# A change to a kernel

A Trainium2 kernel in raw Bass. Each change is traced through the code before it is run; then its result is given, and at the end why.

## The inputs

From the reference program:

~~~python
D_MODEL = 1024
BATCH = 1
SEQ = 512
DEPTH = 1
GRID_W = 64
D_A = D_MODEL
A_BLOCKS = 16
A_BW = D_A // A_BLOCKS
CONV_W = 4
RG_C = 8.0
N_HEADS = 16
HEAD_DIM = 64
D_B = N_HEADS * HEAD_DIM
WIN_R = 8
WIN_C = 16
IN_SPLITS = (D_A, D_A, D_B, D_B, D_B, D_B, D_MODEL, D_MODEL)
IN_COLS = sum(IN_SPLITS)
EPS = 1e-6
DEPTH_2 = 2
HEAD_DIM_2 = 128
N_MEM_TOK = 256
MEM_HEADS = 4
MEM_W = MEM_HEADS * HEAD_DIM_2
A_GROUPS = ((128, 1), (512, 4), (2048, 16))
N_A_GROUPS = len(A_GROUPS)
A_HEADS = 8
A_W = A_HEADS * HEAD_DIM_2
B_Q_HEADS = 8
B_KV_HEADS = 2
B_GROUP = B_Q_HEADS // B_KV_HEADS
B_W = B_Q_HEADS * HEAD_DIM_2
B_KV_W = B_KV_HEADS * HEAD_DIM_2
MIX_W = A_W
BRANCH_W = MIX_W + MEM_W
IN_A = 3 * N_A_GROUPS * A_W + MEM_W + BRANCH_W
IN_B = B_W + 2 * B_KV_W + MEM_W + BRANCH_W
ROPE_THETA = 500000.0
ROT_DIM_A = HEAD_DIM_2 // 4
AXIAL_THETA = 10000.0
Q_BLOCK = 128
N_A = (DEPTH_2 + 1) // 2
N_B = DEPTH_2 // 2
_drawn_inputs = setup_inputs
def setup_inputs(seed=0):
    out = dict(first_inputs(seed))
    for name, value in second_inputs(seed + 1).items():
        if name != "x":
            out[name + "_2"] = value
    return out
def setup_inputs(seed=0):
    import zlib
    import numpy as np
    out = dict(_drawn_inputs(seed))
    spreads = {}
    factors = {'g_pre': 3.185,
     'b_r_f': 8.0,
     'b_i_f': 8.0,
     'b_r_b': 8.0,
     'b_i_b': 8.0,
     'rpb': 8.0,
     'norm_g_2': 8.0,
     'mem_norm_g_2': 8.0,
     'mem_qn_g_2': 8.0,
     'mem_kn_g_2': 8.0,
     'qn_a_2': 8.0,
     'kn_a_2': 8.0,
     'qn_b_2': 8.0,
     'kn_b_2': 8.0}
    for name, (base, spread) in spreads.items():
        noise = np.random.default_rng([zlib.crc32(name.encode()), seed]).standard_normal(out[name].shape)
        drawn = base * np.exp(spread * noise) if base else spread * noise
        out[name] = __import__('jax').numpy.asarray(drawn.astype(out[name].dtype))
    for name, factor in factors.items():
        out[name] = (out[name] * factor).astype(out[name].dtype)
    return out
~~~

## The kernel

This version passes the check below. Parts that the changes do not touch are left out, as marked.

~~~python
from contextlib import ExitStack
import numpy as np
import concourse.bass as bass
from concourse import mybir
F32 = mybir.dt.float32
F32R = mybir.dt.float32r
ALU = mybir.AluOpType
ACT = mybir.ActivationFunctionType
AX_X = mybir.AxisListType.X
P = 128
SEQ = 512
D = 1024
KT = D // P
GRID_W, ROWS = 64, 8
# ... lines 15 to 23 left out
HD = 128
MEM_HEADS = 4
MEM_W = MEM_HEADS * HD
A_GROUPS = 3
A_HEADS = 8
B_HEADS = 8
B_KV = 2
BRANCH = D + MEM_W
YT = BRANCH // P
HALF = YT // 2
# ... lines 34 to 44 left out
        self.n, self.base, self.per = n, dict(base), per
    def number(self, c, k, i):
        per = self.per.get(c, 0)
        return self.base[c] + k + (i * per if per else 0)
# ... lines 49 to 55 left out
class Chain:
    def __init__(self, eng, sem, per):
        self.eng, self.sem, self.per, self.base, self.k = eng, sem, per, 0, 0
    def begin(self, number):
        self.base, self.k = number * self.per, 0
    def at(self, number, k):
        self.base, self.k = number * self.per, k
# ... lines 63 to 65 left out
    def link(self, ins):
        self.step(ins)
        self.eng.wait_ge(self.sem, self.base + self.k)
    def end(self):
        assert self.k == self.per, (self.k, self.per)
def need(eng, sem, value):
    if not isinstance(value, int) or value > 0:
        eng.wait_ge(sem, value)
class Strip:
    def __init__(self, kind, w, col, acts, g, b, n=SEQ, par=0, sub=0, k0=0, kn=KT, qk=None, rp=None, sil=None, v=None,
                 q1=None, t=None, x=None):
        self.kind, self.w, self.col, self.acts, self.g, self.b, self.n = kind, w, col, acts, g, b, n
        self.par, self.sub, self.k0, self.kn = par, sub, k0, kn
        self.qk, self.rp, self.sil, self.v, self.q1, self.t, self.x = qk, rp, sil, v, q1, t, x
        self.first, self.last = k0 == 0, True
        self.prev = None
        self.middle = []
class Unit:
    def __init__(self, kind, lag, par, sub, u, pt0, pt1, o, first, last, yprev, ready, idx=0, mu=0, t=0):
        self.kind, self.lag, self.par, self.sub, self.u, self.pt0, self.pt1 = kind, lag, par, sub, u, pt0, pt1
        self.o, self.first, self.last, self.idx, self.mu, self.t = o, first, last, idx, mu, t
        self.yprev = yprev
        self.ready = ready
        self.groups, self.width = {"n": (4, 256), "a": (1, 768), "b": (2, 512), "m": (4, 256)}[kind]
def two_block_kernel(nc, xT, memT, vecs, w_c, w_in, gate_w, rpb, mask1, w_pa, w_pb, w_o, w_mem_kv, w_in_a,
                     w_in_b, w_out, mask_a, rope_a, rope_b, ident_d, out):
    ctx = ExitStack()
    with ctx:
# ... lines 94 to 104 left out
        mod = sb("mod", [P, 24])
# ... lines 106 to 111 left out
        ones = sb("ones", [P, P])
        eps = sb("eps", [P, 1])
        sq = sb("sq", [P, SEQ])
        acc = sb("acc", [P, SEQ])
# ... lines 116 to 121 left out
        eb = sb("eb", [P, SEQ])
# ... lines 123 to 135 left out
        mod_acc = sb("mod_acc", [P, 3 * D], F32, start)
# ... lines 137 to 166 left out
        x2 = sb("x2", [P, KT, SEQ])
# ... lines 168 to 195 left out
        ps_s = psum("ps_s", 1024)
        ps_t = psum("ps_t", 1024)
        ps_o = psum("ps_o", 512)
# ... lines 199 to 206 left out
        pool_setup, setup, setup_act, mod_steps, mod_done, kv_out, kv_in = (sem(x) for x in (
# ... lines 208 to 210 left out
        fsquared, facc, fsummed, flogged, frstd, fscaled, fnormed, h_hi_ready, h_lo_ready = (sem(x) for x in (
# ... lines 212 to 215 left out
        transposed, t_out0, t_out1, o_ready = (sem(x) for x in ("transposed", "t_out0", "t_out1", "o_ready"))
# ... lines 217 to 228 left out
        def vcol(name, k, n=1):
            at = VEC[name][0] + k
            return vec[:, at:at + n] if isinstance(at, int) else vec[:, bass.ds(at, n)]
        def col_of(t, k):
            return t[:, k:k + 1] if isinstance(k, int) else t[:, bass.ds(k, 1)]
        def tile_of(t, k):
            return t[:, k, :] if isinstance(k, int) else t[:, bass.ds(k, 1), :].rearrange("p a m -> p (a m)")
# ... lines 236 to 244 left out
        def step_block1():
            ticks = []
            for s in range(2):
                lag, g, w = s == 0, 6 * s, rows(w_in)
# ... lines 249 to 251 left out
                prev = dict(lag=lag, par=1 - s, t=s - 1)
                cur = dict(lag=False, par=s, t=s)
                ticks += [
# ... lines 255 to 259 left out
                    (Strip("xa", w, tile2(0, s), H, g + 3, g + 3, par=s, t=s),
                     [("values", units[1]), ("turn_v1", dict(cur, pt0=3 * s, pt1=3 * s, v=s)),
                      ("gates", dict(prev, d=1)), ("out_b", dict(prev, y=2 * (s - 1))), ("decay", prev)]),
                    (Strip("silu", w, tile2(5 * D, s), H, g + 4, g + 4, par=0, sil=2 * s),
                     [("conv", cur), ("root", prev), ("bias", dict(cur, head=0))]),
                    (Strip("silu", w, tile2(D, s), H, g + 5, g + 5, par=1 + s, sil=2 * s + 1),
                     [("out_a", dict(prev, y=2 * (s - 1) + 1)), ("bias", dict(cur, head=1))]),
                ]
            return ticks
# ... lines 269 to 271 left out
                    (Strip("pa", rows(w_pa), tile1(0), (ya_hi, ya_lo), 1, 1, t=0, sil=0), []),
                    (Strip("sigmoid", w, tile1(7 * D), H, 2, 2, par=1, sil=1), []),
                    (Strip("pb", rows(w_pb), tile1(0), (yb_hi, yb_lo), 3, 3, t=0, sil=1), [])]
        def step_mem(layer):
# ... lines 276 to 282 stand in the diff
            return ticks
        def step_a():
            ticks, w = [], rows(w_in_a)
            for s in range(2):
                lag = s == 0
                units = [Unit("a", lag, 1 - s, a, 4 * (s - 1) + a, 7 * (s - 1) + 3 + a, 4 * (s - 1) + a, s - 1, a == 0,
                              a == 3, yprev=s - 1, ready=6 * s, mu=4 * (s - 1) + a) for a in range(4)]
                strips = []
                for part in range(3):
                    for grp in range(A_GROUPS):
                        col = tile2((part * A_GROUPS + grp) * D, s)
                        g, n = 10 * s + len(strips), part * A_GROUPS + grp
                        if part < 2:
                            dst = (("qa", s, grp), ("ka", grp))[part]
                            gain = (("gq", grp), ("kn_a", grp))[part]
                            strips.append(Strip("head", w, col, H, g, g, par=dst, sub=gain, qk=6 * s + n,
# ... lines 299 to 301 left out
                strips.append(Strip("silu", w, tile2(3 * A_GROUPS * D + MEM_W, s), H, 10 * s + 9, 10 * s + 9, par=s,
                                    sil=s))
                hooks = [[] for _ in strips]
# ... lines 305 to 313 left out
        def step_mem_heads(layer, w, q0, gate0):
            w, last = rows(w), MEM_HEADS - 1
# ... lines 316 to 320 left out
            for n, (kind, m) in enumerate(order):
                strips[kind, m] = Strip("head", w, col(q0 + m * P), H, n, n, par=("qm", m % 2), sub=("gq", 4 + layer),
                                        qk=m) if kind == "q" else \
# ... lines 324 to 340 left out
        def step_out(layer, kind):
            w = rows(w_out[layer])
            ticks = [(Strip(kind, w, tile2(0, s), (y_hi, y_lo), 2 * half + s, s, par=s, x=s, k0=half * HALF, kn=HALF),
# ... lines 344 to 347 left out
        def step_b_kv():
            ticks = []
# ... lines 350 to 359 left out
        def step_b():
            ticks, w, gate0 = [], rows(w_in_b), D + 2 * B_KV * P + MEM_W
# ... lines 362 to 364 left out
            for s in range(2):
                q = Strip("head", w, tile1(s * KT // B_KV * P), H, 2 * s, 2 * s, par=("qb", s), sub=("gq", 3), qk=s,
                          rp=s)
                g = Strip("silu", w, tile1(gate0 + s * KT // B_KV * P), H, 2 * s + 1, 2 * s + 1, par=s, sil=s)
                older = s - 2
                q.middle = [("values", unit(older, 0))]
                g.middle = [("values", unit(older, 1)),
                            ("out_y", dict(lag=True, par=s, y=older, head=(s * KT // B_KV, -1)))]
                ticks += [(q, [("turn", unit(older, 1)), ("scores", unit(s - 1, 0))]),
                          (g, [("turn", unit(s - 1, 0)), ("scores", unit(s - 1, 1))])]
            return ticks
        phases = {}
        before = None
        def add(name, n, per, ticks, peel_last=False):
            nonlocal counts, before
# ... lines 380 to 388 stand in the diff
                peel_last=layer > 0)
        add("block1", KT // 2, dict(g=12, b=12, sil=4, u=4, mu=4, pt0=6, pt1=6, v=2, y=4, t=2, q1=4), step_block1())
        counts["t"] = 0
        add("merge", KT, dict(g=4, b=4, sgm=2, y=1, t=1), step_merge())
        add("x1", KT // 2, dict(g=2, b=2, x=2), [(Strip("x1", rows(w_o), tile2(0, s), (m_hi, m_lo), s, s, par=s, x=s),
                                                  []) for s in range(2)], peel_last=True)
        add("a", A_HEADS // 2, dict(g=20, b=20, qk=12, rp=12, sil=2, u=8, mu=8, pt0=14, pt1=8, v=6, y=2), step_a())
        mem_per = dict(g=8, b=8, qk=4, sil=4, u=4, pt0=4, pt1=4, y=4)
        add("a_mem", 1, mem_per, step_mem_heads(0, w_in_a, 3 * A_GROUPS * D, 3 * A_GROUPS * D + MEM_W + D))
        add("a_out", KT // 2, dict(g=4, b=2, x=2), step_out(0, "x_add"))
        add("b_kv", 1, dict(g=4, b=4, qk=2, rp=2, pt0=2, v=2), step_b_kv())
        add("b", B_HEADS // B_KV, dict(g=4, b=4, qk=2, rp=2, sil=2, u=4, pt0=4, pt1=4, y=2), step_b())
        add("b_mem", 1, mem_per, step_mem_heads(1, w_in_b, D + 2 * B_KV * P, D + 2 * B_KV * P + MEM_W + D))
        add("b_out", KT // 2, dict(g=4, b=2, x=2), step_out(1, "x_last"), peel_last=True)
        O_SHIFT = phases["a"].base["y"] - KT
# ... lines 404 to 435 left out
        def run(eng, ph, do_strip, do_hook):
            def step(i, late=True, tail=False, final=False):
                def do(hooks):
                    for name, what in hooks:
                        lag = what["lag"] if isinstance(what, dict) else what.lag
# ... lines 441 to 469 left out
        def head_gain(st):
            return gq[:, st.sub[1]:st.sub[1] + 1] if st.sub[0] == "gq" else vcol(*st.sub)
        def fold(st):
            return 32 if st.par[0] in ("qa", "ka") else 64
        def y_slot(ph, what, i):
            if "head" in what:
                return what["head"][0] + what["head"][1] + i
            return what["slot"] + what["base"] if "slot" in what else \
                ph.number("y", what["y"], i) - ph.base["y"] + what["base"]
# ... lines 479 to 484 stand in the diff
        def _(sp):
            sp.dma_start(vec[:, :], vecs).then_inc(const_in, 16)
            sp.dma_start(ident[:, :], ident_d).then_inc(const_in, 16)
# ... lines 488 to 497 left out
            for name in ("mem0", "mem1", "block1", "merge", "x1", "a", "a_mem", "a_out"):
                run(sp, phases[name], load_strip, hook)
            sp.wait_ge(head_ready, phases["b_kv"].base["rp"])
# ... lines 501 to 504 left out
            for k in range(KT):
                sp.wait_ge(x_tile, phases["b_out"].base["x"] + k + 1)
                sp.dma_start(out[k * P:(k + 1) * P, :], x2[:, k, :]).then_inc(stored, 16)
            sp.wait_ge(stored, 16 * KT)
        @block.tensor
        def _(pe):
            def feature_sum(n_sum, squares, n):
                pe.wait_ge(facc, squares)
                pe.matmul(ps_n[:, 0:n], ones[:, :], acc[:, 0:n], start=True, stop=True).then_inc(fsummed, 1)
            def sum_head(ph, st, i):
                pe_n = ph.number("qk", st.qk, i)
                need(pe, squared, pe_n + 1)
                pe.matmul(ps_n[:, 0:st.n], ones[:, :], sq[:, 0:st.n], start=True, stop=True).then_inc(summed, 1)
            def strip(ph, st, i, final, middle):
# ... lines 519 to 525 left out
                if st.k0 > 0 and isinstance(i, int) and i == 0:
                    pe.wait_ge(y_lo_ready, ph.base["y"])
                for k in range(st.kn):
# ... lines 529 to 538 left out
                    mm = pe.matmul(o, w_hi[s][:, k, :], hi[:, at, :], start=False, stop=end, skip_group_check=True)
                mm.then_inc(strip_done, 1)
            def scores(ph, un, i):
                need(pe, exped, ph.number("u", un.u, i))
                if un.kind == "n":
# ... lines 544 to 546 left out
                    for t in range(4):
                        mm = pe.matmul(ps_s[:, 256 * t:256 * t + 256], q1[un.par][r, P * t:P * t + P],
                                       k1[un.par][r, P * t:P * t + 256], start=True, stop=True)
                elif un.kind == "a":
# ... lines 551 to 553 left out
                    for g in (1, 2):
                        mm = pe.matmul(ps_s[:, SEQ + P * (g - 1):SEQ + P * g], q2[un.par][g][:, own], k2[g][:, own],
                                       start=True, stop=True)
                elif un.kind == "b":
                    need(pe, head_ready, ph.number("rp", un.ready, i))
                    for n in range(2):
                        t = 2 * un.sub + n
                        mm = pe.matmul(ps_s[:, SEQ * n:SEQ * n + SEQ], qb2[un.par][:, P * t:P * t + P],
                                       kb2[un.idx][:, :], start=True, stop=True)
                else:
                    need(pe, normed, ph.number("qk", un.ready, i))
                    for t in range(4):
                        mm = pe.matmul(ps_s[:, 256 * t:256 * t + 256], qb2[un.par][:, P * t:P * t + P],
                                       km[:, un.idx, un.u, :], start=True, stop=True)
                mm.then_inc(scored, 1)
# ... lines 569 to 575 left out
            def values(ph, un, i):
# ... lines 577 to 580 left out
                if un.kind == "n":
                    r = slice(64 * un.sub, 64 * un.sub + 64)
                    for t in range(4):
                        for c in range(2):
                            mm = pe.matmul(ps_o[r, P * t:P * t + P], v1[un.par][:, t + c, r],
                                           pt_sb[:, 256 * t + P * c:256 * t + P * c + P], start=(c == 0),
                                           stop=(c == 1))
                elif un.kind == "a":
                    own = ps_o[:, P * un.sub:P * un.sub + P]
                    for c in range(6):
                        v = v2[0][:, c, :] if c < 4 else v2[c - 3][:, un.sub, :]
                        mm = pe.matmul(own, v, pt_sb[:, P * c:P * c + P], start=(c == 0), stop=(c == 5))
                elif un.kind == "b":
                    pt = pt_sb[:, :].rearrange("p (t c q) -> p t c q", t=2, c=4)
                    for c in range(4):
                        mm = pe.matmul(ps_o[:, 256 * un.sub:256 * un.sub + 256], vb2[un.idx][:, c, :], pt[:, :, c, :],
                                       start=(c == 0), stop=(c == 3))
                else:
                    pt = pt_sb[:, :].rearrange("p (t c q) -> p t c q", t=4, c=2)
                    for c in range(2):
                        mm = pe.matmul(ps_o[:, :], vm[:, un.idx, c, P * un.u:P * un.u + P], pt[:, :, c, :],
                                       start=(c == 0), stop=(c == 1))
                if un.last:
                    mm.then_inc(o_ready, 1)
# ... lines 605 to 612 left out
            def hook(ph, name, what, i):
# ... lines 614 to 625 left out
                elif name == "gates":
# ... lines 627 to 630 left out
                    for n in range(2):
                        mm = pe.matmul(ps_s[:, SEQ * n:SEQ * n + SEQ], gw[par][:, 2 * d + n, :], xc[par][:, :],
                                       start=True, stop=True)
                    mm.then_inc(rg_gates, 1)
            first_split = {phases[name]: first for name, first in (("mem0", 0), ("mem1", 8), ("block1", 16), ("a", 24),
                                                                   ("b_kv", 32))}
            pe.wait_ge(const_in, 32)
            pe.wait_ge(pool_setup, 1)
            feature_sum(0, 8, N_MEM)
            run(pe, phases["mem0"], strip, hook)
            feature_sum(1, 16, SEQ)
# ... lines 642 to 649 stand in the diff
            run(pe, phases["merge"], strip, hook)
            pe.wait_ge(y_lo_ready, phases["x1"].base["y"])
            run(pe, phases["x1"], strip, hook)
            feature_sum(2, 24, SEQ)
# ... lines 654 to 657 left out
            pe.wait_ge(y_lo_ready, phases["a_out"].base["y"] - MEM_HEADS)
            run(pe, phases["a_out"], strip, hook)
# ... lines 660 to 662 left out
            pe.wait_ge(y_lo_ready, phases["b_out"].base["y"] - MEM_HEADS)
            run(pe, phases["b_out"], strip, hook)
        @block.scalar
        def _(act):
            act.preload_act_table_set("natural_log_exp_and_others")
            def split_weights(g, s, half):
# ... lines 669 to 677 stand in the diff
                               scale=1.0 / D).then_inc(flogged, 1)
                act.wait_ge(flogged, n + 1)
                act.activation(dst[:, 0:width], sq[:, 0:width], ACT.Exp, scale=-0.5).then_inc(frstd, 1)
                act.wait_ge(frstd, n + 1)
            def split_h(first, dst, width):
                for k in range(KT):
                    act.wait_ge(fnormed, first + k + 1)
                    act.activation(dst[:, k, :], TMP[k % 2][:, 0:width], ACT.Copy).then_inc(h_hi_ready, 1)
# ... lines 686 to 690 left out
            act.activation(setup_e[:, 0:8], vcol("c", 0, 8), ACT.Exp, scale=-1.0).then_inc(setup_act, 1)
            act.wait_ge(setup, SETUP_ABS)
            act.activation(lam_t[:, 1, :], lam_t[:, 1, :], ACT.Exp, scale=-1.0).then_inc(setup_act, 1)
            def evacuate(ph, st, i):
                src = ps_out[ph.parity("b", st.b)][:, 0:st.n]
                if st.kind in ("pa", "pb"):
                    return
                if st.kind not in ("x1", "x_add", "x_last"):
                    need(act, strip_done, ph.number("g", st.g + 1, i))
                if st.kind == "q1":
                    act.activation(grid(q1[st.par][:, :])[:, :, ::-1, :], grid(src), ACT.Copy, scale=0.125).then_inc(qk1_ready, 1)
                elif st.kind == "k1":
                    act.activation(k1[st.par][:, 64:64 + SEQ], src, ACT.Copy).then_inc(qk1_ready, 1)
                    load_tile(ph, st, i)
                elif st.kind == "v1":
                    act.activation(vt1[:, 64:64 + SEQ], src, ACT.Copy).then_inc(vt_ready, 1)
                elif st.kind == "value":
                    dst = (vt_mem if st.n < SEQ else vt2)[ph.parity("v", st.v)]
                    act.activation(dst[:, 0:st.n], src, ACT.Copy).then_inc(vt_ready, 1)
                elif st.kind == "xa":
                    need(act, conv_ready, ph.number("t", st.t, i))
                    act.activation(xa[:, 2:2 + SEQ].rearrange("p (r c) -> p c r", r=ROWS),
                                   src.rearrange("p (c r) -> p c r", r=ROWS), ACT.Copy).then_inc(xa_ready, 1)
                elif st.kind == "silu":
                    need(act, silu_ready, ph.number("sil", st.sil, i))
                    if ph is phases["block1"]:
                        act.activation(eb[:, :], src, ACT.Tanh, scale=0.5).then_inc(silu_exp, 1)
                    else:
                        act.activation(eb[:, :], src, ACT.Exp, scale=-1.0).then_inc(silu_exp, 1)
                elif st.kind == "sigmoid":
                    need(act, (merge_a, merge_b)[st.par], ph.number("t", 0, i))
                    act.activation(sz[st.par][:, :], src, ACT.Tanh, scale=0.5).then_inc(gate_tanh, 1)
                elif st.kind == "head":
                    need(act, normed, ph.number("qk", st.qk, i))
                    act.activation(sq[:, 0:st.n], src, ACT.Square).then_inc(squared, 1)
                elif st.kind == "x1":
# ... lines 727 to 737 stand in the diff
                for r in range(ROWS):
                    src = bass.AP(tensor=rpb.tensor, offset=t * (15 * 2 * 47) + (ROWS - 1 - r) * 2 * 47,
                                  ap=[[1, 16], [47, 2 * ROWS], [1, 32]])
                    act.dma_start(brow[par][r:P:ROWS, :, :], src).then_inc(brow_in[par], 16)
                need(act, rg_gates, 2 * ph.number("t", st.par - 1, i))
                for b in range(2):
                    r = slice(64 * b, 64 * b + 64)
                    at = 2 * t + b
                    src = gate_w[at:at + 1] if isinstance(at, int) else gate_w[bass.ds(at, 1)]
                    act.dma_start(gw[par][r, :, r], src.rearrange("a i g j -> (a i) g j")).then_inc(gw_in[par], 16)
            def load_x(x, par, i):
# ... lines 749 to 751 left out
                src = xT[at:at + P, :] if isinstance(at, int) else xT[bass.ds(at, P), :]
                act.dma_start(xr[par][:, :], src).then_inc(xr_in[par], 16)
            def scale_head(ph, st, i):
                n = ph.number("qk", st.qk + 1, i)
                need(act, summed, n)
                act.activation(sq[:, 0:st.n], ps_n[:, 0:st.n], ACT.Ln, bias=eps[:, :],
                               scale=1.0 / HD).then_inc(logged, 1)
                need(act, logged, n)
                act.activation(sq[:, 0:st.n], sq[:, 0:st.n], ACT.Exp, scale=-0.5).then_inc(rstd_ready, 1)
            def strip(ph, st, i, final, middle):
# ... lines 762 to 770 stand in the diff
                for g in range(un.groups):
                    r = slice(un.width * g, un.width * g + un.width)
                    e = act.activation(p_sb[:, r], src[:, r], ACT.Exp, bias=nmx[:, g:g + 1], scale=1.0,
                                       accum_out=rs[:, g:g + 1])
# ... lines 775 to 779 left out
            def hook(ph, name, what, i):
                if name == "scores":
                    exps(ph, what, i)
                elif name == "turn":
                    need(act, transposed, ph.number("pt0", what.pt0 + 1, i))
                    act.activation(pt_sb[:, 0:512], ps_t[:, 0:512], ACT.Copy).then_inc(t_out0, 1)
                elif name in ("turn_v1", "turn_v2", "turn_vm"):
# ... lines 787 to 789 left out
                    elif name == "turn_v2":
                        dst, n = what["dst"][:, :, :], 512
                    else:
                        at = (2 * i + what["s"]) * P
# ... lines 794 to 801 stand in the diff
                    at = (at + 2) * P
                    src = w_c[at:at + P, :] if isinstance(at, int) else w_c[bass.ds(at, P), :]
                    act.dma_start(wc_rows[par][:, :], src).then_inc(wc_in[par], 16)
                elif name == "gates":
# ... lines 806 to 809 left out
                    for j in range(2):
                        e = act.activation(t_ri[:, d, j, :], ps_s[:, SEQ * j:SEQ * j + SEQ], ACT.Tanh,
# ... lines 812 to 847 left out
            act.wait_ge(normed, phases["block1"].base["qk"])
            act.wait_ge(t_out0, phases["block1"].base["pt0"])
# ... lines 850 to 863 left out
            act.wait_ge(strip_done, phases["x1"].base["g"])
# ... lines 865 to 867 left out
            act.wait_ge(strip_done, phases["a"].base["g"])
# ... lines 869 to 886 left out
        def _(pool):
# ... lines 888 to 918 left out
            def hook(ph, name, what, i):
# ... lines 920 to 929 left out
                elif name == "out_b":
                    at = ph.number("t", what["t"], i)
                    split_y(ph, what["y"], i, tile_of(yb_lo, at), tile_of(yb_hi, at))
                elif name == "out_a":
                    at = ph.number("t", what["t"], i)
                    split_y(ph, what["y"], i, tile_of(ya_lo, at), tile_of(ya_hi, at))
                elif name == "out_y":
                    at = y_slot(ph, what, i)
                    split_y(ph, what["y"], i, tile_of(y_lo, at), tile_of(y_hi, at))
            split_weights(0, 0)
            split_weights(1, 1)
            split_h(0, mem_lo, mem_hi, N_MEM)
# ... lines 942 to 948 stand in the diff
                pool.memset(k1[s][:, 64 + SEQ:], 0.0)
                pool.memset(gw[s][:, :, :], 0.0)
            pool.memset(vt1[:, 0:64], 0.0)
            pool.memset(vt1[:, 64 + SEQ:], 0.0)
            pool.memset(xa[:, 0:2], 0.0)
            pool.memset(xa[:, 2 + SEQ:], 0.0).then_inc(b1_zeroed, 1)
            run(pool, phases["block1"], strip, hook)
            def merge_strip(ph, st, i, final, middle):
                strip(ph, st, i, final, middle)
                if st.kind == "pb":
                    split_y(ph, 0, i, tile_of(m_lo, i), tile_of(m_hi, i))
            run(pool, phases["merge"], merge_strip, hook)
            run(pool, phases["x1"], strip, hook)
# ... lines 962 to 970 left out
        def _(dve):
            made = [0]
            def link(ins):
                made[0] += 1
                ins.then_inc(setup, 1)
                dve.wait_ge(setup, made[0])
# ... lines 977 to 989 left out
            link(dve.tensor_scalar(lam_t[:, 2, :], lam_t[:, 1, :], 2.0, None, ALU.add))
            link(dve.reciprocal(lam_t[:, 2, :], lam_t[:, 2, :]))
            link(dve.tensor_tensor(lam_t[:, 2, :], lam_t[:, 1, :], lam_t[:, 2, :], ALU.mult))
            link(dve.tensor_tensor(lam_t[:, 3, :], lam_t[:, 2, :], lam_t[:, 2, :], ALU.mult))
            link(dve.tensor_scalar(lam_t[:, 4, :], lam_t[:, 3, :], 1.0 / 19, None, ALU.mult))
            for odd in range(17, 1, -2):
                link(dve.scalar_tensor_tensor(lam_t[:, 4, :], lam_t[:, 4, :], 1.0 / odd, lam_t[:, 3, :], ALU.add,
                                              ALU.mult))
            link(dve.scalar_tensor_tensor(lam_t[:, 4, :], lam_t[:, 4, :], 1.0, lam_t[:, 2, :], ALU.add, ALU.mult))
            link(dve.scalar_tensor_tensor(lam_t[:, 4, :], lam_t[:, 4, :], 2.0, lam_t[:, 0, :], ALU.mult, ALU.add))
            for d in range(2):
                for j, sign in enumerate((-RG_C / 2, RG_C / 2)):
                    link(dve.tensor_scalar(decay[:, d, j, :], lam_t[:, 4, 8 * d:8 * d + 8], sign, None, ALU.mult))
            link(dve.tensor_scalar(half_gate_b[:, :, :].rearrange("p a k -> p (a k)"), vcol("gate_b", 0, 32), 0.5,
                                   None, ALU.mult))
# ... lines 1005 to 1013 stand in the diff
                    dve.wait_ge(facc, n + k + 1)
            def zero_acc(n, fsum):
                dve.wait_ge(fsummed, fsum)
                dve.memset(acc[:, :], 0.0).then_inc(acc_zero, 1)
                dve.wait_ge(acc_zero, n)
            def normalise(n_rstd, first, src, gain, width, shift=None, rstd=sq):
                dve.wait_ge(frstd, n_rstd)
                for k in range(KT):
                    need(dve, h_lo_ready, first + k - 1)
                    t = TMP[k % 2][:, 0:width]
                    ins = dve.scalar_tensor_tensor(t, src[:, k, :], gain[:, k:k + 1], rstd[:, 0:width], ALU.mult,
                                                   ALU.mult)
                    if shift is not None:
                        ins.then_inc(fscaled, 1)
                        dve.wait_ge(fscaled, k + 1)
                        ins = dve.tensor_scalar(t, t, shift[:, k:k + 1], None, ALU.add)
                    ins.then_inc(fnormed, 1)
# ... lines 1031 to 1039 stand in the diff
                        dve.scalar_tensor_tensor(sz_block1[st.par][:, :], eb[:, :], 1.0, src, ALU.add,
                                                 ALU.mult).then_inc(silu_ready, 1)
                    else:
                        silu_chain.begin(n - phases["merge"].base["sil"])
                        silu_chain.link(dve.tensor_scalar(eb[:, :], eb[:, :], 1.0, None, ALU.add))
                        silu_chain.link(dve.reciprocal(eb[:, :], eb[:, :]))
                        silu_chain.end()
                        dve.tensor_tensor(sz[st.par][:, :], src, eb[:, :], ALU.mult).then_inc(silu_ready, 1)
                elif st.kind == "pa":
                    need(dve, strip_done, ph.number("g", st.g + 1, i))
                    need(dve, gate_tanh, ph.number("sgm", st.sil + 1, i))
                    dve.scalar_tensor_tensor(ta[:, :], sz[0][:, :], 1.0, src, ALU.add, ALU.mult).then_inc(merge_a, 1)
                elif st.kind == "pb":
# ... lines 1053 to 1055 left out
                    dve.scalar_tensor_tensor(tb[:, :], sz[1][:, :], 1.0, src, ALU.add, ALU.mult).then_inc(merge_b, 1)
# ... lines 1057 to 1060 left out
                elif st.kind == "x1":
                    x = ph.number("x", st.x, i)
                    need(dve, strip_done, ph.number("g", st.g + 1, i))
                    dve.tensor_scalar(xt[:, :], src, col_of(mod[:, :], 16 + x), 0.5, ALU.mult,
# ... lines 1065 to 1067 left out
                    grid = "p (c a r) -> p a r c"
                    for a in range(4):
                        ins = dve.tensor_tensor(
                            tile_of(x2, x).rearrange("p (a r c) -> p a r c", a=4, r=ROWS)[:, a],
# ... lines 1072 to 1085 stand in the diff
                dve.scalar_tensor_tensor(dst, src, head_gain(st), sq[:, 0:st.n], ALU.mult,
                                         ALU.mult).then_inc(normed, 1)
                if st.rp is None:
                    return
                need(dve, normed, ph.number("qk", st.qk + 1, i))
# ... lines 1091 to 1094 left out
            def strip(ph, st, i, final, middle):
                if st.prev is not None and st.prev.qk is not None:
                    scale_head(ph, st.prev, i)
                middle()
                evacuate(ph, st, i)
            def softmax(ph, un, i):
# ... lines 1101 to 1129 left out
                for g in range(un.groups):
                    r = slice(un.width * g, un.width * g + un.width)
                    ins = dve.tensor_scalar(p_sb[:, r], p_sb[:, r], rs[:, g:g + 1], None, ALU.mult)
                ins.then_inc(probs_ready, 1)
            def hook(ph, name, what, i):
                if name == "scores":
                    softmax(ph, what, i)
                elif name == "turn":
                    need(dve, transposed, ph.number("pt0", what.pt0 + 1, i))
                    n = what.groups * what.width
                    dve.tensor_copy(pt_sb[:, 512:n], ps_t[:, 512:n]).then_inc(t_out1, 1)
# ... lines 1141 to 1146 stand in the diff
                    if isinstance(at, int) and at == 0:
                        ins = dve.tensor_scalar(mod_acc[:, :], rows_in[:, :], silu_c[:, 0:1], None, ALU.mult)
                    else:
                        need(dve, mod_steps, at)
                        ins = dve.scalar_tensor_tensor(mod_acc[:, :], rows_in[:, :], col_of(silu_c[:, :], at),
                                                       mod_acc[:, :], ALU.mult, ALU.add)
                    ins.then_inc(mod_steps, 1)
                elif name == "conv":
# ... lines 1155 to 1158 left out
                    taps = [col_of(vcol("conv_w", 8 * j, 8), t) for j in range(4)]
                    conv_chain.link(dve.tensor_scalar(xc[par][:, :], xa[:, 0:SEQ], taps[0],
                                                      col_of(vcol("conv_b", 0, 8), t), ALU.mult, ALU.add))
                    for j in range(1, 4):
                        ins = dve.scalar_tensor_tensor(xc[par][:, :], xa[:, j:j + SEQ], taps[j], xc[par][:, :],
# ... lines 1164 to 1168 left out
                elif name == "decay":
                    t, par = ph.number("t", what["t"], i), what["par"]
                    need(dve, rg_tanh, 2 * t + 2)
                    for d in range(2):
                        ins = dve.scalar_tensor_tensor(t_ri[:, d, 1, :], t_ri[:, d, 1, :], 1.0, xc[par][:, :], ALU.add,
# ... lines 1174 to 1191 left out
                elif name == "out_a":
# ... lines 1193 to 1198 left out
                    gate = sz_block1[1 + what["par"]]
# ... lines 1200 to 1203 left out
                elif name in ("out_b", "out_y"):
# ... lines 1205 to 1211 left out
                    gate = sz[0] if name == "out_b" else sz[what["par"]]
                    if name == "out_b":
                        for q in range(4):
                            tile = [grid(a[:, :])[:, q] for a in (y_tmp, ps_o, gate)]
                            ins = dve.scalar_tensor_tensor(tile[0], tile[1][:, ::-1, :], 0.5, tile[2], ALU.mult,
                                                           ALU.mult)
                        ins.then_inc(y_ready, 1)
                    else:
                        dve.tensor_tensor(y_tmp[:, :], ps_o[:, :], gate[:, :], ALU.mult).then_inc(y_ready, 1)
            sum_squares(SQ["mem"], N_MEM)
            zero_acc(1, 1)
            def normalise_mem(layer):
                dve.wait_ge(frstd, 1)
                for k in range(KT):
                    need(dve, h_lo_ready, 8 * layer + k - 1)
                    dve.scalar_tensor_tensor(TMP[k % 2][:, 0:N_MEM], mem_x[:, k, :],
                                             vcol("mem_norm_g", 8 * layer + k), mem_rstd[:, :], ALU.mult,
# ... lines 1229 to 1231 left out
            dve.wait_ge(strip_done, phases["mem1"].base["g"])
            normalise_mem(1)
            sum_squares(SQ["pre"], SEQ)
# ... lines 1235 to 1244 stand in the diff
            dve.wait_ge(frstd, 3)
            zero_acc(3, 3)
            for k in range(KT):
                dve.scalar_tensor_tensor(x2[:, k, :], x2[:, k, :], vcol("g_final", k), sq[:, :], ALU.mult,
                                         ALU.mult).then_inc(x_normed, 1)
            sum_squares(SQ["a"], SEQ)
            normalise(4, 24, x2, vcol("norm_g", 0, 8), SEQ)
# ... lines 1252 to 1255 left out
            run(dve, phases["a_out"], strip, hook)
            normalise(5, 32, x2, vcol("norm_g", 8, 8), SEQ)
# ... lines 1258 to 1284 left out
    return dict(mask1=np.ascontiguousarray(mask1), mask_a=mask_a, rope_a=np.stack([cos_a, sin_a]),
                rope_b=np.stack([cos_b, sin_b]), ident_d=np.eye(P, dtype=np.float32))
def kernel(**inputs):
# ... lines 1288 to 1300 left out
    qk = w_in_a[:, :6 * D].reshape(D, 6 * A_HEADS, HD)[:, :, perm].reshape(D, 6 * D)
# ... lines 1302 to 1321 left out
~~~

## The check

Each version is built for the chip and then run in the instruction-level simulator with its race detector on. The run must end, and the outputs must be finite and agree with the reference within bounds. A version can fail by a data race, a semaphore race, a deadlock, NaN or inf, wrong values, a read of memory that it has not written, or a refusal by the build. The simulator fills memory that was never written with NaN and refuses most reads of bytes that still belong to an earlier tile.

## Change 1, to the kernel above

~~~diff
--- before.py
+++ after.py
@@ -276,7 +276,7 @@
             ticks, w = [], rows(w_mem_kv[layer])
             for s in range(2):
                 ticks += [(Strip("head", w, tile2(0, s), (mem_hi, mem_lo), 2 * s, 2 * s, n=N_MEM, par=("km", layer, s),
-                                 qk=s, sub=("mem_kn", layer)), []),
+                                 qk=s, sub=("mem_kn", layer)), [("mod_load", dict(lag=s == 0, s=1 - s, m=s - 1))]),
                           (Strip("value", w, tile2(MEM_W, s), (mem_hi, mem_lo), 2 * s + 1, 2 * s + 1, n=N_MEM, v=s),
                            [("turn_vm", dict(lag=False, pt0=s, v=s, layer=layer, s=s)),
                             ("mod", dict(lag=False, s=s))])]
@@ -380,9 +380,11 @@
             ph = Phase(n, counts, per)
             ph.ticks, ph.before, ph.peel_last = ticks, before, peel_last
             last = None
-            for strip, _ in ticks:
-                if strip is not None:
-                    strip.prev, last = last, strip
+            for strip, hooks in ticks:
+                strip.prev, last = last, strip
+                if strip.kind == "silu" and name != "block1":
+                    at = [what for what, _ in hooks + [("values", None)]].index("values")
+                    hooks.insert(at, ("gate", dict(lag=False, strip=strip)))
             counts, before, phases[name] = ph.after(), ph, ph
         for layer in range(2):
             add(f"mem{layer}", MEM_HEADS // 2, dict(g=4, b=4, qk=2, pt0=2, v=2, m=2), step_mem(layer),
@@ -479,6 +481,7 @@
         def grid(t):
             return t.rearrange("p (t c r) -> p t c r", t=4, r=ROWS)
         SQ = dict(mem=0, pre=8, x1=16, a=24, a_out=32)
+        SQUARES = [sq, eb]
         TMP = [p_sb[:, 0:SEQ], p_sb[:, SEQ:2 * SEQ]]
         block = ctx.enter_context(nc.Block())
         @block.sync
@@ -642,8 +645,10 @@
             run(pe, phases["mem1"], strip, hook)
             pe.wait_ge(mod_steps, KT)
             for j in range(24):
-                mm = pe.matmul(ps_s[:, j:j + 1], mod_acc[:, P * j:P * j + P], ones[:, 0:1], start=True, stop=True)
-            mm.then_inc(mod_done, 1)
+                bank = ps_s if j < 16 else ps_o
+                mm = pe.matmul(bank[:, j:j + 1], mod_acc[:, P * j:P * j + P], ones[:, 0:1], start=True, stop=True)
+                if j in (15, 23):
+                    mm.then_inc(mod_done, 1)
             pe.wait_ge(b1_zeroed, 1)
             run(pe, phases["block1"], strip, hook)
             pe.wait_ge(y_lo_ready, phases["merge"].base["y"])
@@ -669,9 +674,9 @@
                 need(act, raw_in[s], 16 * (half + 1))
                 need(act, strip_done, g - 1)
                 act.activation(w_hi[s][:, :, :], raw[s][:, :, :], ACT.Copy).then_inc(hi_ready, 1)
-            def square(n, src, width):
-                need(act, facc, n)
-                act.activation(sq[:, 0:width], src, ACT.Square).then_inc(fsquared, 1)
+            def square(n, src, width, par=None):
+                need(act, facc, n - 1)
+                act.activation(SQUARES[n % 2 if par is None else par][:, 0:width], src, ACT.Square).then_inc(fsquared, 1)
             def feature_rstd(n, width, dst=sq):
                 act.wait_ge(fsummed, n + 1)
                 act.activation(sq[:, 0:width], ps_n[:, 0:width], ACT.Ln, bias=eps[:, :],
@@ -727,11 +732,11 @@
                     x = ph.number("x", st.x, i)
                     need(act, x_tile, x + 1)
                     load_x(x, st.par, i)
-                    square(SQ["x1"] + x, tile_of(x2, x), SEQ)
+                    square(SQ["x1"] + x, tile_of(x2, x), SEQ, st.par)
                 elif st.kind == "x_add" and st.last:
                     x = ph.number("x", st.x, i)
                     need(act, x_tile, x + 1)
-                    square(SQ["a_out"] - ph.base["x"] + x, tile_of(x2, x - ph.base["x"]), SEQ)
+                    square(SQ["a_out"] - ph.base["x"] + x, tile_of(x2, x - ph.base["x"]), SEQ, st.par)
             def load_tile(ph, st, i):
                 t, par = ph.number("t", st.par, i), st.par
                 need(act, comb_ready, 2 * ph.number("t", st.par - 1, i))
@@ -762,9 +767,13 @@
                 if st.prev is not None and st.prev.qk is not None:
                     scale_head(ph, st.prev, i)
                 middle()
-                evacuate(ph, st, i)
+                summed_up = st.kind in ("x1", "x_add", "x_last")
+                if not summed_up:
+                    evacuate(ph, st, i)
                 if not final:
                     split_weights(ph.number("g", st.g + 2, i), ph.parity("g", st.g + 2), ph.half("g", st.g + 2, i))
+                if summed_up:
+                    evacuate(ph, st, i)
             def exps(ph, un, i):
                 need(act, maxed, ph.number("u", un.u + 1, i))
                 src = p_sb if un.kind in "na" else ps_s
@@ -794,8 +803,8 @@
                         c = slice(at, at + P) if isinstance(at, int) else bass.ds(at, P)
                         dst, n = v_mem[:, what["layer"], :, c], 256
                     act.activation(dst, ps_t[:, 0:n].rearrange("p (c d) -> p c d", d=P), ACT.Copy).then_inc(t_out0, 1)
-                elif name == "mod":
-                    at, par = ph.number("m", what["s"], i), what["s"]
+                elif name == "mod_load":
+                    at, par = ph.number("m", what["m"], i), what["s"]
                     if isinstance(at, int) and at + 2 >= KT:
                         return
                     need(act, mod_steps, at + 1)
@@ -942,7 +951,7 @@
             run(pool, phases["mem0"], strip, hook)
             split_h(8, mem_lo, mem_hi, N_MEM)
             run(pool, phases["mem1"], strip, hook)
-            pool.wait_ge(mod_done, 1)
+            pool.wait_ge(mod_done, 2)
             split_h(16, h_lo, h_hi, SEQ)
             for s in range(2):
                 pool.memset(k1[s][:, 0:64], 0.0)
@@ -1005,9 +1014,11 @@
             for name, n, at in (("qn_a", 3, 0), ("qn_b", 1, 3), ("mem_qn", 2, 4)):
                 link(dve.tensor_scalar(gq[:, at:at + n], vcol(name, 0, n), QK_SCALE, None, ALU.mult))
             setup_total.append(made[0])
-            def accumulate(n, width):
+            def accumulate(n, width, par=None):
                 need(dve, fsquared, n + 1)
-                dve.tensor_tensor(acc[:, 0:width], acc[:, 0:width], sq[:, 0:width], ALU.add).then_inc(facc, 1)
+                need(dve, facc, n)
+                term = SQUARES[n % 2 if par is None else par]
+                dve.tensor_tensor(acc[:, 0:width], acc[:, 0:width], term[:, 0:width], ALU.add).then_inc(facc, 1)
             def sum_squares(n, width):
                 for k in range(KT):
                     accumulate(n + k, width)
@@ -1031,9 +1042,9 @@
             silu_chain = Chain(dve, silu_steps, 2)
             rg_chain = Chain(dve, rg_steps, RG_STEPS)
             conv_chain = Chain(dve, conv_steps, 3)
-            def evacuate(ph, st, i):
+            def evacuate(ph, st, i, gate_turn=False):
                 src = ps_out[ph.parity("b", st.b)][:, 0:st.n]
-                if st.kind == "silu":
+                if st.kind == "silu" and (gate_turn or ph is phases["block1"]):
                     n = ph.number("sil", st.sil, i)
                     need(dve, silu_exp, n + 1)
                     if ph is phases["block1"]:
@@ -1072,14 +1083,14 @@
                             xt[:, :].rearrange(grid, a=4, r=ROWS)[:, a],
                             xr[st.par][:, :].rearrange(grid, a=4, r=ROWS)[:, a], ALU.add)
                     ins.then_inc(x_tile, 1)
-                    accumulate(SQ["x1"] + x, SEQ)
+                    accumulate(SQ["x1"] + x, SEQ, st.par)
                 elif st.kind in ("x_add", "x_last") and st.last:
                     x = ph.number("x", st.x, i)
                     need(dve, strip_done, ph.number("g", st.g + 1, i))
                     t = tile_of(x2, x - ph.base["x"])
                     dve.tensor_tensor(t, src, t, ALU.add).then_inc(x_tile, 1)
                     if st.kind == "x_add":
-                        accumulate(SQ["a_out"] - ph.base["x"] + x, SEQ)
+                        accumulate(SQ["a_out"] - ph.base["x"] + x, SEQ, st.par)
             def scale_head(ph, st, i):
                 src, dst = ps_out[ph.parity("b", st.b)][:, 0:st.n], head_dst(ph, st, i)
                 need(dve, rstd_ready, ph.number("qk", st.qk + 1, i))
@@ -1141,6 +1152,8 @@
                 elif name == "turn_v1":
                     need(dve, transposed, ph.number("pt0", what["pt0"] + 1, i))
                     dve.tensor_copy(v1[what["par"]][:, 4, :], ps_t[:, 512:640]).then_inc(t_out1, 1)
+                elif name == "gate":
+                    evacuate(ph, what["strip"], i, gate_turn=True)
                 elif name == "mod":
                     at, rows_in = ph.number("m", what["s"], i), wc_rows[what["s"]]
                     need(dve, wc_in[what["s"]], 16 * (ph.half("m", what["s"], i) + 1))
@@ -1235,10 +1248,12 @@
             run(dve, phases["mem1"], strip, hook)
             zero_acc(2, 2)
             dve.wait_ge(mod_done, 1)
-            link(dve.tensor_tensor(mod[:, :], ps_s[:, 0:24], vcol("b_c", 0, 24), ALU.add))
+            link(dve.tensor_tensor(mod[:, 0:16], ps_s[:, 0:16], vcol("b_c", 0, 16), ALU.add))
             link(dve.tensor_scalar(g_scale[:, :], mod[:, 8:16], 1.0, None, ALU.add))
             link(dve.tensor_tensor(g_scale[:, :], g_scale[:, :], vcol("g_pre", 0, 8), ALU.mult))
             normalise(2, 16, x0, g_scale, SEQ, shift=mod, rstd=x_rstd)
+            dve.wait_ge(mod_done, 2)
+            link(dve.tensor_tensor(mod[:, 16:24], ps_o[:, 16:24], vcol("b_c", 16, 8), ALU.add))
             run(dve, phases["block1"], strip, hook)
             run(dve, phases["merge"], strip, hook)
             run(dve, phases["x1"], strip, hook)
~~~

### Trace

1. The diff, hunk by hunk.
 - `step_mem`: the head tick gains hook `mod_load` (`wc_rows`, `mod_steps`, `wc_in`).
 - `add`: drops the `is not None` guard; inserts a `gate` hook for each silu strip outside block1.
 - `SQUARES = [sq, eb]`.
 - PE mod matmuls: j<16 to `ps_s`, the rest to `ps_o`; `mod_done` now reaches 2.
 - `square`: waits `facc >= n-1` and alternates buffers. The x1 and x_add calls pass `st.par`.
 - ACT `strip`: weight split goes before evacuation for x1, x_add and x_last.
 - ACT hook `mod` becomes `mod_load`. Pool waits `mod_done` 2.
 - DVE `accumulate`: new `facc >= n` wait, alternating term. DVE silu work moves to `gate`.
 - DVE `mod` is computed in two parts.

2. `mod_load` numbers. `add` gives mem0 and mem1 two trips each, `m=2`, so the bases are 0 and 4. ACT uses `at = number("m", s-1, i)` and `par = 1-s`, then loads chunk at+2.
 - mem0, i=0: s=0 is lagged; s=1 gives at=0, par 0, chunk 2.
 - i=1: s=0 gives at=1, par 1, chunk 3; s=1 gives at=2, chunk 4. The trailing lagged trip (i=2, s=0) gives at=3, chunk 5, par 1.
 - mem1: at=4 gives chunk 6; at=5 gives chunk 7; at=6 and at=7 return, provided `at` is an int. `peel_last=layer > 0` peels mem1's last trip.
 Every chunk parity equals its slot.

3. Do the counts on `wc_in` still match? DVE `mod` for chunk 5 waits `16 * (half + 1)` = 48 on slot 1; chunks 1, 3, 5 give 48. The overwrite of a slot is held by `need(act, mod_steps, at + 1)`. ACT at=0 waits for 1, posted by DVE in the preceding value tick, which does not wait on anything later from ACT. No cycle appears. The body of `run` that issues the lagged tail is left out; block1's lagged units use the same mechanism.

4. Squares, buffer reuse. square 0 and 1 skip the wait (-1, 0). square 2 writes `sq` and waits `facc >= 1`, which accumulate 0, the reader of `sq`, posts. square 7 writes `eb` and waits 6, posted by accumulate 5, the last `eb` reader. Accumulate n waits `fsquared >= n+1` and picks the same `n % 2`. For x1, n=16+x and par=s=x%2; for a_out the base is subtracted, so n=32+local x, par s. The buffers agree on both engines.

5. Is `acc` still chained? Previously fsquared n+1 implied facc n. Now it only implies n-1, and ScalarE may be one ahead. The Trainium skill says a VectorE read after its own write needs a semaphore. `need(dve, facc, n)` supplies it; `zero_acc` waits on `acc_zero` itself.

6. `sq` beside other users. `feature_rstd` overwrites `sq` after `fsummed`, which PE posts only after `facc` reaches 8, 16, 24 and so on, so both terms were read. square 24 follows the final normalisation, where DVE reads `sq` eight times. `facc >= 24` was already met in the old version, so that protection never came from `facc`; the wait is in left-out lines and the change does not weaken it.

7. `eb` beside silu. First block1 silu: ACT writes `eb` with `silu_ready` at 0. The last DVE reader is accumulate 15; ACT already waited `fsummed` 2 in the pre rstd, so it is ordered. square 17 in x1 writes `eb`, with `facc >= 16` long met; but `need(act, x_tile, x + 1)` comes first, and DVE posts x_tile 2 after all its block1 silu reads in its FIFO. In a_out, square 33 waits x_tile likewise, after every gate read. Between square 31 and phase a's first Exp stands a feature sum that needs facc 32. Ordered.

8. ACT split before evacuation. `split_weights` waits `strip_done >= g-1` with g two ahead, i.e. this strip's completion, which PE posts without needing ACT's square. The old x_tile wait merely follows now. No hang.

9. `gate`. DVE order in a tick: middle, (no evacuation), turn/scores, gate, values. It waits `silu_exp` n+1, posted by ACT in its strip, before hooks. ACT's next Exp waits `silu_ready` n, so `eb` is held; chain numbers stay in order because `begin` uses the same n. Softmax needs PE's scores of this tick, which precede PE's later strips. So a later PE strip waiting for the bank does not block it. In `step_b`, `out_y` on `sz[s]` is in `g.middle`, before the gate rewrites `sz[s]`: same order as before. The mem_heads hook lists are left out; there a hooked `out_y` without `values` would come before the gate. Whether any tick has a None strip is also unseen; every printed tick has a strip.

10. PSUM split. `ps_s` 0:1024 fp32 is two banks, `ps_o` is one bank. At `mod_done` 1 DVE reads `ps_s[:, 0:16]` while PE writes `ps_o`: different banks. Each matmul has start and stop, so clearing bits harms nothing. `mm` at j=15 and 23 posts 1 and 2, and PE matmuls complete in order.

11. Who uses `mod` 16:24 and `ps_o` next? DVE reads `ps_o[:, 16:24]` after `mod_done` 2, before `run(block1)`. PE first writes `ps_o` in `values`, after a softmax that DVE issues later. `mod[:, 16 + x]` is read only in x1. normalise uses 0:8 as shift; `g_scale` reads 8:16. All are written and linked.

12. `mod_acc` lifetime. PE now reads columns 2048 to 3071 after `mod_done` 1. Pool's memsets, which may overlay it, wait for 2. DVE meanwhile writes `mod`, `g_scale` and `TMP`; ACT's `split_h` may write `h_hi` once fnormed is posted. Whether `h_hi` overlaps `mod_acc`, or SP waits only for 1 before an overlaid load, is in left-out lines. `h_hi` is live through later phases, so nothing printed shows an overlap. Pool's wait for 2 cannot deadlock DVE's `h_lo_ready` wait, since PE posts 2 unaided.

13. Weighing. No printed line shows a fault. The riskiest new access is ACT's square into `eb`, closed by the `x_tile` and `fsummed` waits, with the early `mod_done` 1 next, whose consumers use separate banks. The forecast is a pass, with residual doubt on hidden overlays of `mod_acc`.

Verdict before the run: it passes the check (chance of passing: 77 in 100).

### Result

The version passed the check.

## Why change 1 passed

A near version failed with a data race:

~~~text
PsumBankConflict: PSUM bank conflict (core 0): PE WRITE(ps_t) and the earlier Activation READ(ps_t) both use PSUM bank 5, partitions 0-31, and nothing orders them: the earlier instruction is Activation instruction #105 and engine PE is only synchronized with Activation instructions through #103.
Prior Instruction I-6403 : ACT Activation wait:S[transposed]>=8 out=[dt.float32@v_mem_set+1408:[[2048, 128], [512, 2], [1, 128]]] in=[dt.float32@ps_t_set:[[1024, 128], [1, 256]], 0, 1, 0] func=ActivationFunctionType.Copy  update:S[t_out0]++1
[cut]
~~~

From that version to this one:

~~~diff
--- before.py
+++ after.py
@@ -384,5 +384,6 @@
                 strip.prev, last = last, strip
                 if strip.kind == "silu" and name != "block1":
-                    hooks.append(("gate", dict(lag=False, strip=strip)))
+                    at = [what for what, _ in hooks + [("values", None)]].index("values")
+                    hooks.insert(at, ("gate", dict(lag=False, strip=strip)))
             counts, before, phases[name] = ph.after(), ph, ph
         for layer in range(2):
@@ -645,5 +646,5 @@
             pe.wait_ge(mod_steps, KT)
             for j in range(24):
-                bank = ps_s if j < 16 else ps_t
+                bank = ps_s if j < 16 else ps_o
                 mm = pe.matmul(bank[:, j:j + 1], mod_acc[:, P * j:P * j + P], ones[:, 0:1], start=True, stop=True)
                 if j in (15, 23):
@@ -1253,5 +1254,5 @@
             normalise(2, 16, x0, g_scale, SEQ, shift=mod, rstd=x_rstd)
             dve.wait_ge(mod_done, 2)
-            link(dve.tensor_tensor(mod[:, 16:24], ps_t[:, 16:24], vcol("b_c", 16, 8), ALU.add))
+            link(dve.tensor_tensor(mod[:, 16:24], ps_o[:, 16:24], vcol("b_c", 16, 8), ALU.add))
             run(dve, phases["block1"], strip, hook)
             run(dve, phases["merge"], strip, hook)
~~~

The easiest place to break is the new destination of matmuls j = 16 to 23. Before them PE waits only `pe.wait_ge(mod_steps, KT)`, which shows that DVE finished the accumulation and says nothing of ACT's last copy out of `ps_t`.

The message names that pair: PE's `ps_t` write in bank 5 against Activation #105, a Copy reading 256 columns of `ps_t` into `v_mem` after `transposed >= 8`. The two mem phases make 2 x 2 x 2 = 8 increments of `transposed`, so this is the last `turn_vm`. PE was synchronized only through #103.

This version uses `bank = ps_s if j < 16 else ps_o`. In the printed lines `ps_o` is written by `values` and read by `out_*`, and the mem ticks hold neither, so no earlier reader needs a wait. `ps_s` is equally unused there.

Afterwards, `dve.wait_ge(mod_done, 2)` orders DVE's read behind j = 23, and that read is issued before DVE's block1. `mod_done` 1 releases only `ps_s[:, 0:16]` while PE writes another bank. The Trainium skill's PSUM page requires engines to be ordered per bank and quadrant, whatever the columns.

On a chip. No chip run of this version is shown, and a pass in the simulator leaves that open.

The trace in hindsight. The forecast was right. Steps 10 and 11 covered the separate banks during the early release, and DVE's `ps_o` read before block1. They asked who uses `ps_o` next, but not which engine might still be reading it when PE starts; that earlier side is exactly what broke with `ps_t`. The pass settles, for the checker, the doubts left open over hidden overlays of `mod_acc` in step 12 and over the unseen hook lists in step 9. Step 3 leaned on the unprinted body of `run`, step 6 on a left-out wait before square 24, and step 11's order of the first `values` write on the unprinted waits of `values`.

To carry over. When a matmul result moves to another PSUM tensor, look backward as well as forward: find the last reader of that bank on every engine and the PE wait that covers it, since a wait on one engine's progress (`mod_steps` from DVE) does not cover another's read that the first engine had not itself waited for.
